# Rescheduling of the precomputed w_down quarter sums: part of the DRAM copy and accumulate DMAs moves from the early marks into the gate/up loop, one DMA per slot

A Trainium2 kernel in Tile, reviewed for correctness before it was run.

## The reference

~~~python
import numpy as np
import jax
import jax.numpy as jnp
from jax import lax
D_MODEL = 2048
BATCH = 1
SEQ = 512
DEPTH = 1
MEM_LEN = 256
EPS = 1e-6
NEG = -1e30
BIG = 1e30
NSA_HEADS = 8
NSA_KV_HEADS = 2
NSA_GROUP = NSA_HEADS // NSA_KV_HEADS
NSA_DK = 128
NSA_DV = 128
CMP_LEN = 32
CMP_STRIDE = 16
CMP_HIDDEN = 256
SEL_BLOCK = 64
SEL_TOP = 16
WINDOW = 512
NSA_QBLOCK = 64
GLA_HEADS = 4
GLA_DK = 128
GLA_DV = 256
GLA_GATE_RANK = 16
GLA_GATE_NORM = 16.0
GLA_CHUNK = 64
D_MIX = NSA_HEADS * NSA_DV + GLA_HEADS * GLA_DV
MEM_HEADS = 4
MEM_DH = 128
D_FF = -(-8 * D_MODEL // (3 * 256)) * 256
IN_SIZES = (
    NSA_HEADS * NSA_DK,
    NSA_KV_HEADS * NSA_DK, NSA_KV_HEADS * NSA_DV,
    NSA_KV_HEADS * NSA_DK, NSA_KV_HEADS * NSA_DV,
    NSA_KV_HEADS * NSA_DK, NSA_KV_HEADS * NSA_DV,
    3 * NSA_HEADS,
    GLA_HEADS * GLA_DK, GLA_HEADS * GLA_DK,
    GLA_HEADS * GLA_DV,
    GLA_GATE_RANK,
    GLA_HEADS * GLA_DV,
)
D_IN = sum(IN_SIZES)
kernel_name = 'hymba_nsa_gla_alibi_memory_block'
def rms_norm(u, g):
    uf = u.astype(jnp.float32)
    y = uf * lax.rsqrt(jnp.mean(uf * uf, axis=-1, keepdims=True) + EPS)
    return (y * g.astype(jnp.float32)).astype(u.dtype)
def alibi_slopes(n):
    return jnp.exp2(-8.0 * jnp.arange(1, n + 1, dtype=jnp.float32) / n)
def split_points():
    return np.cumsum(np.array(IN_SIZES))[:-1].tolist()
def nsa_mixer(q, k_cmp, v_cmp, k_slc, v_slc, k_win, v_win, gates,
              g_q, g_kc, g_ks, g_kw, pe_k, pe_v, w_ck1, w_ck2, w_cv1, w_cv2):
    f32 = jnp.float32
    B, T = q.shape[0], q.shape[1]
    HKV, G, QB = NSA_KV_HEADS, NSA_GROUP, NSA_QBLOCK
    n_cmp = (T - CMP_LEN) // CMP_STRIDE + 1
    n_sel = T // SEL_BLOCK
    n_top = min(SEL_TOP, n_sel)
    n_qb = T // QB
    ratio = SEL_BLOCK // CMP_STRIDE
    lead = CMP_LEN // CMP_STRIDE - 1
    tok = jnp.arange(n_cmp)[:, None] * CMP_STRIDE + jnp.arange(CMP_LEN)[None, :]
    def compress(u, pe, w1, w2):
        blk = u[:, tok] + pe[None, None, :, None, :]
        blk = blk.transpose(0, 1, 3, 2, 4).reshape(B, n_cmp, HKV, -1)
        return (jax.nn.silu(blk @ w1) @ w2).transpose(0, 2, 1, 3)
    kc = rms_norm(compress(k_cmp, pe_k, w_ck1, w_ck2), g_kc)
    vc = compress(v_cmp, pe_v, w_cv1, w_cv2)
    cmp_end = jnp.arange(n_cmp) * CMP_STRIDE + (CMP_LEN - 1)
    cmp_mid = jnp.arange(n_cmp).astype(f32) * CMP_STRIDE + 0.5 * (CMP_LEN - 1)
    r = np.arange(ratio + lead)
    st = CMP_STRIDE * (r - lead)
    ov = jnp.asarray((np.minimum(st + CMP_LEN, SEL_BLOCK) - np.maximum(st, 0)) / CMP_STRIDE, f32)
    sel_idx = jnp.arange(n_sel)[:, None] * ratio + jnp.asarray(r)[None, :]
    ksb = rms_norm(k_slc, g_ks).reshape(B, n_sel, SEL_BLOCK, HKV, NSA_DK).transpose(0, 3, 1, 2, 4)
    vsb = v_slc.reshape(B, n_sel, SEL_BLOCK, HKV, NSA_DV).transpose(0, 3, 1, 2, 4)
    pad_t = ((0, 0), (0, 0), (WINDOW, 0), (0, 0))
    kwp = jnp.pad(rms_norm(k_win, g_kw).transpose(0, 2, 1, 3), pad_t)
    vwp = jnp.pad(v_win.transpose(0, 2, 1, 3), pad_t)
    slopes = alibi_slopes(NSA_HEADS).reshape(HKV, G)
    sl5 = slopes[None, :, :, None, None]
    sl6 = slopes[None, :, :, None, None, None]
    jb = jnp.arange(n_sel)
    bi = jnp.arange(B)[:, None, None, None]
    hi = jnp.arange(HKV)[None, :, None, None]
    qn = rms_norm(q, g_q) * (NSA_DK ** -0.5)
    qs = qn.reshape(B, n_qb, QB, HKV, G, NSA_DK).transpose(1, 0, 3, 4, 2, 5)
    gs = gates.reshape(B, n_qb, QB, HKV, G, 3).transpose(1, 0, 3, 4, 2, 5)
    def block(args):
        c, qb, gb = args
        t = c * QB + jnp.arange(QB)
        s = jnp.einsum('bkgtd,bknd->bkgtn', qb, kc).astype(f32)
        vis = t[:, None] >= cmp_end[None, :]
        s = jnp.where(vis, s - sl5 * (t[:, None].astype(f32) - cmp_mid[None, :]), NEG)
        p = jax.nn.softmax(s, axis=-1)
        p = jnp.where(jnp.any(vis, axis=-1)[:, None], p, 0.0)
        o_cmp = jnp.einsum('bkgtn,bknd->bkgtd', p.astype(vc.dtype), vc)
        imp = jnp.pad(p.sum(2), ((0, 0), (0, 0), (0, 0), (lead, lead)))
        imp = jnp.einsum('bktjr,r->bktj', imp[..., sel_idx], ov)
        cur = (t // SEL_BLOCK)[:, None]
        forced = (jb == 0) | (jb == cur) | (jb == cur - 1)
        score = jnp.where(forced, BIG, jnp.where(jb <= cur, imp, NEG))
        top_s, top_i = lax.top_k(score, n_top)
        ks_g = ksb[bi, hi, top_i]
        vs_g = vsb[bi, hi, top_i]
        pos = top_i[..., None] * SEL_BLOCK + jnp.arange(SEL_BLOCK)
        tt = t[:, None, None]
        ok = (top_s > 0.5 * NEG)[..., None] & (pos <= tt)
        s = jnp.einsum('bkgtd,bktnsd->bkgtns', qb, ks_g).astype(f32)
        s = jnp.where(ok[:, :, None], s - sl6 * (tt - pos).astype(f32)[:, :, None], NEG)
        p = jax.nn.softmax(s.reshape(s.shape[:4] + (-1,)), axis=-1).reshape(s.shape)
        o_slc = jnp.einsum('bkgtns,bktnsd->bkgtd', p.astype(vs_g.dtype), vs_g)
        kw = lax.dynamic_slice_in_dim(kwp, c * QB, QB + WINDOW, axis=2)
        vw = lax.dynamic_slice_in_dim(vwp, c * QB, QB + WINDOW, axis=2)
        pos_w = c * QB - WINDOW + jnp.arange(QB + WINDOW)
        dw = t[:, None] - pos_w[None, :]
        okw = (dw >= 0) & (dw < WINDOW) & (pos_w >= 0)[None, :]
        s = jnp.einsum('bkgtd,bksd->bkgts', qb, kw).astype(f32)
        s = jnp.where(okw, s - sl5 * dw.astype(f32), NEG)
        p = jax.nn.softmax(s, axis=-1)
        o_win = jnp.einsum('bkgts,bksd->bkgtd', p.astype(vw.dtype), vw)
        return gb[..., 0:1] * o_cmp + gb[..., 1:2] * o_slc + gb[..., 2:3] * o_win
    out = lax.map(block, (jnp.arange(n_qb), qs, gs))
    return out.transpose(1, 0, 4, 2, 3, 5).reshape(B, T, NSA_HEADS, NSA_DV)
def gla_mixer(q, k, v, log_a):
    B, T, H, DK = q.shape
    DV = v.shape[-1]
    C = GLA_CHUNK
    n = T // C
    def chunks(u):
        return u.astype(jnp.float32).reshape(B, n, C, H, -1).transpose(1, 0, 3, 2, 4)
    causal = jnp.tril(jnp.ones((C, C), bool))[:, :, None]
    def step(S, inp):
        qc, kc, vc, ac = inp
        b = jnp.cumsum(ac, axis=2)
        decay = jnp.exp(jnp.where(causal, b[:, :, :, None, :] - b[:, :, None, :, :], -jnp.inf))
        attn = jnp.einsum('bhid,bhjd,bhijd->bhij', qc, kc, decay)
        o = (jnp.einsum('bhij,bhjv->bhiv', attn, vc)
             + jnp.einsum('bhid,bhdv->bhiv', qc * jnp.exp(b), S))
        b_end = b[:, :, -1:, :]
        S = (S * jnp.exp(b_end[:, :, 0, :, None])
             + jnp.einsum('bhjd,bhjv->bhdv', kc * jnp.exp(b_end - b), vc))
        return S, o
    S0 = jnp.zeros((B, H, DK, DV), jnp.float32)
    _, o = lax.scan(step, S0, (chunks(q), chunks(k), chunks(v), chunks(log_a)))
    return o.transpose(1, 0, 3, 2, 4).reshape(B, T, H, DV)
def hybrid_layer(x, mem, g_mix, w_in, b_nsa_gate, g_q, g_kc, g_ks, g_kw, pe_k, pe_v,
                 w_ck1, w_ck2, w_cv1, w_cv2, g_nsa_out, w_gk2, b_gk, g_gla_out, w_out,
                 g_cross, g_mem, w_cq, w_ck, w_cv, g_cq, g_ck, w_co, g_ffn, w_gu, w_down):
    B, T, _ = x.shape
    M = mem.shape[1]
    h = rms_norm(x, g_mix)
    (q, k_c, v_c, k_s, v_s, k_w, v_w, g_logit,
     q_l, k_l, v_l, a_l, r_l) = jnp.split(h @ w_in, split_points(), axis=-1)
    def heads(u, nh):
        return u.reshape(B, T, nh, -1)
    hkv = NSA_KV_HEADS
    gates = jax.nn.sigmoid(g_logit + b_nsa_gate).reshape(B, T, NSA_HEADS, 3)
    o_nsa = nsa_mixer(heads(q, NSA_HEADS), heads(k_c, hkv), heads(v_c, hkv), heads(k_s, hkv),
                      heads(v_s, hkv), heads(k_w, hkv), heads(v_w, hkv), gates,
                      g_q, g_kc, g_ks, g_kw, pe_k, pe_v, w_ck1, w_ck2, w_cv1, w_cv2)
    o_nsa = rms_norm(o_nsa, g_nsa_out).reshape(B, T, -1)
    log_a = jax.nn.log_sigmoid((a_l @ w_gk2 + b_gk).astype(jnp.float32)) / GLA_GATE_NORM
    o_gla = gla_mixer(heads(q_l, GLA_HEADS) * (GLA_DK ** -0.5), heads(k_l, GLA_HEADS),
                      heads(v_l, GLA_HEADS), heads(log_a, GLA_HEADS))
    o_gla = rms_norm(o_gla, g_gla_out).astype(x.dtype).reshape(B, T, -1) * jax.nn.silu(r_l)
    x = x + jnp.concatenate([o_nsa, o_gla], axis=-1) @ w_out
    hq = rms_norm(x, g_cross)
    hm = rms_norm(mem, g_mem)
    cq = rms_norm((hq @ w_cq).reshape(B, T, MEM_HEADS, MEM_DH), g_cq) * (MEM_DH ** -0.5)
    ck = rms_norm((hm @ w_ck).reshape(B, M, MEM_HEADS, MEM_DH), g_ck)
    cv = (hm @ w_cv).reshape(B, M, MEM_HEADS, MEM_DH)
    s = jnp.einsum('bthd,bmhd->bhtm', cq, ck).astype(jnp.float32)
    p = jax.nn.softmax(s, axis=-1).astype(cv.dtype)
    x = x + jnp.einsum('bhtm,bmhd->bthd', p, cv).reshape(B, T, -1) @ w_co
    hf = rms_norm(x, g_ffn)
    gg, uu = jnp.split(hf @ w_gu, 2, axis=-1)
    return x + (jax.nn.silu(gg) * uu) @ w_down
def setup_inputs(seed: int = 0) -> dict:
    key = jax.random.key(seed)
    keys = iter(jax.random.split(key, 40))
    L = DEPTH
    def nrm(shape, scale):
        return scale * jax.random.normal(next(keys), shape, jnp.float32)
    def gain(n):
        return 1.0 + nrm((L, n), 0.05)
    return {
        'x': nrm((BATCH, SEQ, D_MODEL), 1.0),
        'mem': nrm((BATCH, MEM_LEN, D_MODEL), 1.0),
        'g_mix': gain(D_MODEL),
        'w_in': nrm((L, D_MODEL, D_IN), D_MODEL ** -0.5),
        'b_nsa_gate': nrm((L, 3 * NSA_HEADS), 0.1),
        'g_q': gain(NSA_DK),
        'g_kc': gain(NSA_DK),
        'g_ks': gain(NSA_DK),
        'g_kw': gain(NSA_DK),
        'pe_k': nrm((L, CMP_LEN, NSA_DK), 0.5),
        'pe_v': nrm((L, CMP_LEN, NSA_DV), 0.5),
        'w_ck1': nrm((L, CMP_LEN * NSA_DK, CMP_HIDDEN), (CMP_LEN * NSA_DK) ** -0.5),
        'w_ck2': nrm((L, CMP_HIDDEN, NSA_DK), CMP_HIDDEN ** -0.5),
        'w_cv1': nrm((L, CMP_LEN * NSA_DV, CMP_HIDDEN), (CMP_LEN * NSA_DV) ** -0.5),
        'w_cv2': nrm((L, CMP_HIDDEN, NSA_DV), CMP_HIDDEN ** -0.5),
        'g_nsa_out': gain(NSA_DV),
        'w_gk2': nrm((L, GLA_GATE_RANK, GLA_HEADS * GLA_DK), GLA_GATE_RANK ** -0.5),
        'b_gk': nrm((L, GLA_HEADS * GLA_DK), 0.1),
        'g_gla_out': gain(GLA_DV),
        'w_out': nrm((L, D_MIX, D_MODEL), D_MIX ** -0.5),
        'g_cross': gain(D_MODEL),
        'g_mem': gain(D_MODEL),
        'w_cq': nrm((L, D_MODEL, MEM_HEADS * MEM_DH), D_MODEL ** -0.5),
        'w_ck': nrm((L, D_MODEL, MEM_HEADS * MEM_DH), D_MODEL ** -0.5),
        'w_cv': nrm((L, D_MODEL, MEM_HEADS * MEM_DH), D_MODEL ** -0.5),
        'g_cq': gain(MEM_DH),
        'g_ck': gain(MEM_DH),
        'w_co': nrm((L, MEM_HEADS * MEM_DH, D_MODEL), (MEM_HEADS * MEM_DH) ** -0.5),
        'g_ffn': gain(D_MODEL),
        'w_gu': nrm((L, D_MODEL, 2 * D_FF), D_MODEL ** -0.5),
        'w_down': nrm((L, D_FF, D_MODEL), D_FF ** -0.5),
    }
def reference(x, mem, g_mix, w_in, b_nsa_gate, g_q, g_kc, g_ks, g_kw, pe_k, pe_v,
              w_ck1, w_ck2, w_cv1, w_cv2, g_nsa_out, w_gk2, b_gk, g_gla_out, w_out,
              g_cross, g_mem, w_cq, w_ck, w_cv, g_cq, g_ck, w_co, g_ffn, w_gu, w_down):
    for l in range(DEPTH):
        x = hybrid_layer(x, mem, g_mix[l], w_in[l], b_nsa_gate[l], g_q[l], g_kc[l], g_ks[l],
                         g_kw[l], pe_k[l], pe_v[l], w_ck1[l], w_ck2[l], w_cv1[l], w_cv2[l],
                         g_nsa_out[l], w_gk2[l], b_gk[l], g_gla_out[l], w_out[l],
                         g_cross[l], g_mem[l], w_cq[l], w_ck[l], w_cv[l], g_cq[l], g_ck[l],
                         w_co[l], g_ffn[l], w_gu[l], w_down[l])
    return x
_drawn_inputs = setup_inputs
def setup_inputs(seed=0):
    import zlib
    import numpy as np
    out = dict(_drawn_inputs(seed))
    spreads = {}
    factors = {'b_nsa_gate': 3.769,
     'g_q': 2.798,
     'g_kc': 7.227,
     'g_ks': 4.789,
     'g_kw': 4.935,
     'b_gk': 3.853,
     'g_gla_out': 3.239,
     'g_cross': 8.0,
     'g_mem': 8.0,
     'g_cq': 8.0,
     'g_ck': 8.0,
     'g_ffn': 8.0}
    for name, (base, spread) in spreads.items():
        noise = np.random.default_rng([zlib.crc32(name.encode()), seed]).standard_normal(out[name].shape)
        drawn = base * np.exp(spread * noise) if base else spread * noise
        out[name] = jnp.asarray(drawn.astype(out[name].dtype))
    for name, factor in factors.items():
        out[name] = (out[name] * factor).astype(out[name].dtype)
    return out
~~~

## The kernel before

This version passed the check below.

Parts that the change does not touch are left out, as marked.

~~~python
import math
from contextlib import ExitStack
import numpy as np
import concourse.bass as bass
import concourse.tile as tile
from concourse import mybir
from concourse._compat import with_exitstack
F32 = mybir.dt.float32
F32R = mybir.dt.float32r
U32 = mybir.dt.uint32
AF = mybir.ActivationFunctionType
OP = mybir.AluOpType
AX = mybir.AxisListType
T = 512
D = 2048
KT = D // 128
MEM = 256
NT = T // 128
D_FF = 5632
NF = D_FF // 128
KP = KT // 2
NB = D_FF // 512
AHEAD = 150
EVICT = 170
NK = NF // 2
NH = 8
GH = 4
GATE_NORM = 16.0
EPS = 1e-6
HEAD_SCALE = 128.0 ** -0.5
LEVELS = (64, 32, 16, 8, 4, 2, 1)
UM = {s: 128 + 128 * n for n, s in enumerate(LEVELS)}
POFF = (0, 128, 384, 768)
PTB = 1
MIX_ORDER = (0, 1, 4, 5, 2, 3, 8, 9, 10, 11, 12, 6, 13, 14, 15, 7)
IN_ORDER = (1, 2, 8, 3, 9, 4, 10, 5, 11, 6, 12, 7, 13)
TOFF = (0, 512, 896, 1152)
W_SUM, W_NORM, W_LEVEL = 3, 2, 2
LAG = 3
SUMS = ((80, 190, 16), (222, 268, 4), (298, 388, 14), (440, 546, 10))
SV = {}
_n = 0
for _name, _w in (("g_mix", 16), ("g_cross", 16), ("g_mem", 16), ("g_ffn", 16), ("g_q", 1), ("g_kc", 1),
                  ("g_ks", 1), ("g_kw", 1), ("g_nsa", 1), ("g_gla", 2), ("b_gk", 4), ("g_cq", 1), ("g_ck", 1),
                  ("b_gate", 24), ("pe_k", 32), ("pe_v", 32), ("eps", 1), ("one", 1), ("valid", 4)):
    SV[_name] = (_n, _n + _w)
    _n += _w
NSV = _n
@with_exitstack
def hybrid_block(ctx: ExitStack, tc: tile.TileContext, x_t, mem_t, sv, cmat, umask, w_a, w_r67, w_v, w_vg, w_v3,
                 w_vsw, w_gk2, w_c1, w_c2, w_out, w_cq, w_ck, w_cv, w_co, w_gu, w_down, y_t):
    nc = tc.nc
    V, S, G, PE = nc.vector, nc.scalar, nc.gpsimd, nc.tensor
    const = ctx.enter_context(tc.tile_pool(name="const", bufs=1))
    held = ExitStack()
    pool_b = held.enter_context(tc.tile_pool(name="sbb", bufs=1))
    first = ExitStack()
    pool = first.enter_context(tc.tile_pool(name="sba", bufs=1, side="right"))
    LATE = {"X", "P", "PH", "PL", "Q", "n", "e", "st", "ss", "sm", "mn", "cf"}
    dram = ctx.enter_context(tc.tile_pool(name="dram", bufs=8, space=bass.MemoryType.DRAM))
    psp = ctx.enter_context(tc.tile_pool(name="ps", bufs=1, space=bass.MemoryType.PSUM))
    def sb(shape, tag, bufs, dt=F32):
        return (pool_b if tag in LATE else pool).tile(shape, dt, name=tag, tag=tag, bufs=bufs)
    def small(tag, bufs):
        return sb([128, 32], tag, bufs)
    def triple(tag):
        return small(tag, 2)[:, :3 * NT].rearrange("p (a i) -> p a i", i=NT)
    for tag, n, bufs in (("wh", 1024, 3), ("wl", 1024, 3), ("w", 1024, 2)):
        sb([128, n], tag, bufs, F32 if tag == "w" else F32R)
    def bank(tag):
        return psp.tile([128, 512], F32, name=tag, tag=tag, bufs={"mm": 3, "s": 2, "t": 2, "o": 1}[tag])
    BUFS = {"X": 32, "KV": 12, "M": 4, "Q": 4, "st": 4, "e": 2, "q1": 2, "n": 3, "on": 3, "rs": 1, "ss": 1}
    def row(tag, dt=F32):
        return sb([128, 512], tag, BUFS[tag], dt)
    last_mm = [None]
    def mm(*args, **kw):
        last_mm[0] = PE.matmul(*args, **kw)
    class Flows:
        def __init__(self):
            self.now, self.live, self.marks = 0, [], []
        def start(self, gen):
            f = [0, gen]
            self.live.append(f)
            self.step(f)
        def step(self, f):
            try:
                f[0] = self.now + next(f[1])
            except StopIteration:
                self.live.remove(f)
        def tick(self):
            self.now += 1
            while self.marks and self.marks[0][0] <= self.now:
                self.marks.pop(0)[1]()
            for f in list(self.live):
                if f[0] <= self.now:
                    self.step(f)
        def until(self, ready):
            while not ready():
                self.tick()
        def drain(self):
            self.until(lambda: not self.live)
    flows = Flows()
    td = [dram.tile([128, 2048], F32, name="td", tag="td", bufs=NK) for kp in range(NK)]
    def add_quarters(j, accumulate):
        dst = [td[i % NK][:, 1024 * (i // NK):1024 * (i // NK) + 1024] for i in (j, j - NK)]
        def go():
            if accumulate:
                i = G.dma_start(dst[0], dst[1] if j >= NK else w_down[1, j], accum_op=OP.add, max_dma_last_dim=2048)
            else:
                i = G.dma_start(dst[0], w_down[0 if j >= NK else 3, j % NK])
            tc.add_manual_dep(i.ins, last_mm[0].ins.name,
                              mybir.DependencyInfo(mybir.DependencyClass.Sync, mybir.DependencyReason.DATA),
                              reason="in its turn")
        return go
    sums = [add_quarters(j, k) for j in range(2 * NK) for k in range(2)]
    for a, b, n in SUMS:
        flows.marks += [(a + i * (b - a) // (2 * n), sums.pop(0)) for i in range(2 * n)]
    def split(hi, lo, src, gain=None):
        if gain is None:
            return S.copy(hi, src), V.tensor_sub(lo, src, hi)
        return (S.activation(hi, src, AF.Copy, scale=gain),
                V.scalar_tensor_tensor(lo, src, gain, hi, op0=OP.mult, op1=OP.subtract))
    last_cast = [None]
    def split_row(src, gain=None, tag="X"):
        pair = row(tag, F32R), row(tag, F32R)
        last_cast[0] = split(*pair, src, gain)[0]
        return pair
    class Weights:
        def __init__(self, src, cols, cut=1024, ahead=400, raws=(), step=1024):
            self.src, self.cols, self.cut, self.step, self.raws, self.parts = src, cols, cut, step, raws, []
            self.done = False
            if ahead:
                with tc.high_priority(offset=ahead):
                    while len(self.parts) * cut < cols:
                        self.load()
        def load(self):
            a = len(self.parts) * self.cut
            n = min(self.cut, self.cols - a)
            if self.raws:
                raw = sb([128, 1280], *self.raws[len(self.parts)])
            else:
                raw = sb([128, 1024], "w", 2)
            hi, lo = sb([128, 1024], "wh", 3, F32R), sb([128, 1024], "wl", 3, F32R)
            for b in range(0, n, self.step):
                c = slice(b, min(b + self.step, n))
                nc.sync.dma_start(raw[:, c], self.src[:, a + c.start:a + c.stop])
                split(hi[:, c], lo[:, c], raw[:, c])
            self.parts.append((hi, lo))
        def __call__(self, a, n):
            if a // self.cut == len(self.parts):
                self.load()
            hi, lo = self.parts[a // self.cut]
            c = a % self.cut
            return hi[:, c:c + n], lo[:, c:c + n]
    def mm3(ps, lhs, rhs, start, stop, again=False):
        mm(ps, lhs[0], rhs[0], start=start, stop=False, skip_group_check=again)
        mm(ps, lhs[0], rhs[1], start=False, stop=False, skip_group_check=again)
        mm(ps, lhs[1], rhs[0], start=False, stop=stop, skip_group_check=again)
    def part(pair, a, n):
        return pair[0][:, a:a + n], pair[1][:, a:a + n]
    held_vecs = const.tile([128, 192], F32, name="vecs")
    vecs = held_vecs[:, :NSV]
    ident = const.tile([128, 128], F32, name="ident")
    cm = pool.tile([128, 640], F32, name="cm")
    nc.sync.dma_start(vecs, sv)
    S.preload_act_table_set("natural_log_exp_and_others")
    ones_r = pool.tile([128, 128], F32R, name="ones_r")
# ... lines 168 to 172 left out
    ones = pool.tile([128, 64], F32, name="ones")
# ... lines 174 to 183 left out
    g_q, g_cq = gains[:, 0:1], gains[:, 1:2]
    def inv_rms(dst, src, n, tmp):
        S.activation(dst, src, AF.Ln, bias=eps, scale=1.0 / n)
        S.activation(dst, dst, AF.Exp, scale=-0.5)
        S.activation(tmp, dst, AF.Square)
        V.scalar_tensor_tensor(tmp, src, n * EPS, tmp, op0=OP.add, op1=OP.mult)
        V.tensor_scalar(tmp, tmp, -0.5 / n, 1.5, op0=OP.mult, op1=OP.add)
        V.tensor_mul(dst, dst, tmp)
    def column_sums(sq, cols=T, tag="n", ps="s", wait=1, ahead=0):
# ... lines 193 to 205 left out
    def token_norm_col(ss, n, tiles, more=None):
# ... lines 207 to 211 left out
        rc = const.tile([128, 8], F32, name="rc", tag="rc", bufs=4)[:, :tiles]
        inv_rms(rc, ps[:, :tiles], n, const.tile([128, 32], F32, name="rt", tag="rt", bufs=1)[:, :tiles])
        return rc
    def head_norm(ps, rs, gain, dst, cols=T):
        q1 = row("q1")[:, :cols]
        if len(rs.shape) == 3:
            V.tensor_mul(q1.rearrange("p (a n) -> p a n", a=2), ps.rearrange("p (a n) -> p a n", a=2), rs)
        else:
# ... lines 220 to 230 left out
    def wide(dt=F32):
        return sb([128, 544], "KS", 4, dt)
    def project(w, src, cols=T, m=128):
        ps = bank("mm")
        for kt in range(len(src)):
            mm3(ps[:m, :cols], w(m * kt, m), src[kt], start=kt == 0, stop=kt == len(src) - 1)
            if kt % (2 * T // cols) == 1:
                flows.tick()
        return ps[:m, :cols]
    def natural(src, lhs, cols, n, before=None, after=None, tags=("mm", "mm", "o", "mm"), fine=False):
        acc = [bank(tags[i]) for i in range(n)]
        for kq in range(4):
            if before:
                before(kq)
            if fine and kq == 0:
                w = Weights(src[kq], 4 * cols, ahead=0, raws=(("P", 2), ("P", 2)), step=512)
            else:
                w = Weights(src[kq], 4 * cols, 1024 // cols * cols, 20 if fine and kq == 1 else 400)
            for k in range(4):
                kt = 4 * kq + k
# ... lines 251 to 267 left out
    def spill(t):
        d = dram.tile([128, 512], F32, name="spill")
# ... lines 270 to 289 left out
    def x_ahead(kq):
        while kq and len(xg) < min(4 * kq + 4, KT):
            load_x(len(xg))
        if kq == 3:
            flows.start(x_norm())
    def x_lhs(kt, i):
        if kt == len(xg):
            load_x(kt)
        return part(xg[kt], 128 * i, 128)
# ... lines 299 to 316 left out
    gates = pool.tile([128, NT, 24], F32, name="gates")
    def in_tile(n):
        return project(Weights(w_a[n], 2048), xg)
    def gate_logits(acc):
# ... lines 321 to 325 left out
        for i in range(NT):
            r = rc[:, i:i + 1]
            for c in range(0, 96, 32):
                V.tensor_scalar(al[:, i, c:c + 16], acc[i][:, :16], r, None, op0=OP.mult)
            V.scalar_tensor_tensor(gates[:, i], acc[i][:, 16:40], r, vecs[:, a:a + 24], op0=OP.mult, op1=OP.add)
        yield 1
        S.activation(gates, gates, AF.Exp, scale=-1.0)
        V.tensor_scalar(gates, gates, 1.0, None, op0=OP.add)
        V.reciprocal(gates, gates)
        gcmp = gates.rearrange("p i (h b) -> p i h b", b=3)[:, :, :, 0]
# ... lines 336 to 350 left out
    fold = pool.tile([128, 64], F32, name="fold")
# ... lines 352 to 359 left out
    def gla_head(h, qk):
# ... lines 361 to 368 left out
        la = row("q1")
        V.tensor_scalar(la, pz, b, 0.0, op0=OP.add, op1=OP.min)
        V.tensor_sub(la, la, t1)
        for j in range(0, T, 64):
            V.tensor_tensor_scan(c[:, j:j + 64], ones, la[:, j:j + 64], 0.0, op0=OP.mult, op1=OP.add)
        ends = small("ends", 2)
        e64, e128 = ends[:, :8], ends[:, 8:12]
        c8 = c.rearrange("p (n s) -> p n s", s=64)
        V.tensor_copy(e64, c8[:, :, 63])
        V.tensor_sub(u.rearrange("p (n s) -> p n s", s=64), e64[:, :, None].to_broadcast([128, 8, 64]), c8)
        while len(qk) < 2:
            yield 1
        q, k = qk
# ... lines 382 to 411 left out
        def prepare(s):
# ... lines 413 to 415 left out
            if s >= 64:
                src = [t.rearrange("p (n t s) -> p n t s", t=2, s=s) for t in (u, c)]
            if s > 64:
                e = e64 if s == 128 else e128
# ... lines 420 to 428 left out
            elif s < 64:
                c3 = c.rearrange("p (n s) -> p n s", s=2 * s)
                far = bank("t")
                V.tensor_sub(far.rearrange("p (n s) -> p n s", s=2 * s), c3,
                             c3[:, :, s - 1:s].to_broadcast([128, T // (2 * s), 2 * s]))
                src = [far.rearrange("p (n t s) -> p n t s", t=2, s=s)] * 2
                sign = -1.0
            S.activation(e4[:, :, 0], src[0][:, :, 0], AF.Exp, scale=sign / GATE_NORM)
            if s > 64:
                S.activation(e4[:, :, 1], src[1][:, :, 1], AF.Exp, scale=1.0 / GATE_NORM)
            else:
                to, of = (t.rearrange("p (a u n t s) -> p a u n t s", a=2, u=2, t=2, s=s)
# ... lines 441 to 510 left out
    def compress_blocks(us, pe, lu):
# ... lines 512 to 516 left out
        for kv in range(2):
            src = us[kv].rearrange("p (n l) -> p l n", l=16)
            V.tensor_add(blk[:, :, 32 * kv:32 * kv + 31], src[:, l0:l0 + 8, n0:n0 + 31], p8)
        halves = []
        for a in range(0, 8, 4):
# ... lines 522 to 538 left out
    def compress_end(acc):
# ... lines 540 to 545 left out
        S.activation(h1, pre, AF.Exp, scale=-1.0)
        V.tensor_scalar(h1, h1, 1.0, None, op0=OP.add)
        V.reciprocal(h1, h1)
        V.tensor_mul(h1, pre, h1)
# ... lines 550 to 568 left out
    vc = pool.tile([96, 256], F32R, name="vc")
    done = set()
    def finish(gen, name):
        yield from gen
        done.add(name)
    def compressed_keys(acc):
        ht = yield from compress_end(acc)
# ... lines 576 to 611 left out
    def nsa_head(h, ps):
# ... lines 613 to 640 left out
        def visible(i, s):
            V.scalar_tensor_tensor(pc[:, i], cdist[:, 32 * i:32 * i + 32], sl[:, i:i + 1], s, op0=OP.mult, op1=OP.add)
        def weigh_blocks():
            V.tensor_reduce(mn[:, 0, :], pc, axis=AX.X, op=OP.min)
# ... lines 645 to 658 left out
        for b in range(2):
            p = sb([128, 1280], "P", 2)
            ps_.append(p)
            for i in range(NT):
# ... lines 663 to 675 left out
                m = mn[:, 1 + b, i:i + 1]
                V.tensor_tensor_reduce(pi, s, pi, scale=1.0, scalar=3e38, op0=OP.add, op1=OP.min, accum_out=m)
                V.tensor_mul(m, m, sc[:, i:i + 1])
                S.activation(pi, pi, AF.Exp, bias=m, scale=neg[:, i:i + 1], accum_out=sm[:, 1 + b, i:i + 1])
# ... lines 680 to 682 left out
            scale(b)
        done.add(("s", h))
        while "vc" not in done or h and ("a", h - 1) not in done:
            yield 1
# ... lines 687 to 693 left out
        for b in range(2):
# ... lines 695 to 715 left out
            weigh(NT - 1)
        done.add(("a", h))
        t = row("st" if h < 4 else "M")
        S.copy(t, o)
# ... lines 720 to 861 left out
    for m in range(KT):
        ps = begun[m] if m < 2 else project(Weights(w_out[m], 2048), mixp)
        added = V.tensor_add(xs[m], ps, xs[m])
        if m % 2 == 0:
            x1d.append(dram.tile([128, 1024], F32, name="x1", tag="x1", bufs=KP))
# ... lines 867 to 880 left out
    def cross_norm(ss):
        yield 1
        r = token_norm_col(ss, D, NT)
        r2 = const.tile([128, 8], F32, name="rc", tag="rc", bufs=4)[:, :4]
# ... lines 885 to 943 left out
    pool1 = ctx.enter_context(tc.tile_pool(name="sb1", bufs=1, side="right", reuse_waits="tile"))
    BUFS2 = {"T2": 8, "raw": 3, "qh": 5, "ql": 4, "PA": 16, "PB": 16, "C": 8, "hT": 1}
    COLS2 = {"raw": 2048, "qh": 1024, "ql": 1024, "PB": 1280}
    def sb1(tag, dt=F32):
        return pool1.tile([128, COLS2.get(tag, 512)], dt, name=tag, tag=tag, bufs=BUFS2[tag])
    for tag in ("T2", "raw", "qh", "ql"):
        sb1(tag)
    pool1.tile([128, 24], F32, name="pad")
    done_split = [None]
    def split_cols(raw, a, n):
        hi, lo = sb1("qh", F32R), sb1("ql", F32R)
        done_split[0] = split(hi[:, :n], lo[:, :n], raw[:, a:a + n])
        return hi, lo
    def wide_weights(src, ahead, queue):
        with tc.high_priority(offset=ahead):
            raw = sb1("raw")
            w = []
            for a in (0, 1024):
                queue.dma_start(raw[:, a:a + 1024], src[:, a:a + 1024])
                w.append(split_cols(raw, a, 1024))
        return lambda a, n: part(w[a // 1024], a % 1024, n)
# ... lines 965 to 1032 left out
    pool2 = ctx.enter_context(tc.tile_pool(name="sb2", bufs=1, reuse_waits="tile"))
    def sb2(tag, dt=F32):
        return pool2.tile([128, COLS2.get(tag, 512)], dt, name=tag, tag=tag, bufs=BUFS2[tag])
# ... lines 1036 to 1038 left out
    for g in x1d:
        if len(x1) < 8:
            for c in (0, 512):
                t = sb2("PA")
# ... lines 1043 to 1050 left out
    ss, ssd = sb2("hT"), dram.tile([128, 512], F32, name="ss", tag="ss", bufs=1)
# ... lines 1052 to 1089 left out
    def add_tile(m):
# ... lines 1091 to 1097 left out
        if m % 4 == 0:
            x2d.append(dram.tile([128, 2048], F32, name="x2", tag="x2", bufs=4))
# ... lines 1100 to 1103 left out
        if m == 1:
            G.dma_start(ssd, sq)
        elif m:
            G.dma_start(ssd if m % 2 else ss, sq, accum_op=OP.add)
    kept = [None] * KP
    def weights_1(n, kp):
        raw = sb1("raw")
        nc.sync.dma_start(raw[:, :1536], w_gu[n, kp, :, 512:2048])
        V.tensor_sub(raw[:, 0:1024], raw[:, 0:1024], raw[:, 512:1536])
        a = split_cols(raw, 0, 1024)
        V.tensor_add(raw[:, 1536:2048], raw[:, 0:512], raw[:, 1024:1536])
        kept[kp] = sb1("T2")
        S.copy(kept[kp], raw[:, 1536:2048])
        b = split_cols(raw, 1024, 1024)
        return part(b, 512, 512), part(b, 0, 512), part(a, 0, 512), part(a, 512, 512)
    def weights_2(n, kp):
        raw = sb1("raw")
        nc.sync.dma_start(raw[:, :1024], w_gu[n, kp, :, 0:1024])
        V.tensor_sub(raw[:, 1024:1536], raw[:, 0:512], kept[kp])
        a = split_cols(raw, 0, 1024)
        b = split_cols(raw, 1024, 512)
        return part(a, 0, 512), part(b, 0, 512), part(a, 512, 512)
    def weights_a(kp):
        p = kp + LAG
        with tc.high_priority(offset=60):
            if p >= KP:
                if p not in both_raw:
                    both_raw[p] = raw = sb1("raw")
                    for i in range(2):
                        if kp + i < KP:
                            nc.sync.dma_start(raw[:, 1024 * i:1024 * i + 512], w_gu[0, kp + i, :, 1536:2048])
                            nc.sync.dma_start(raw[:, 1024 * i + 512:1024 * i + 1024], w_gu[0, kp + i, :, 0:512])
                            both_raw[p + i] = raw
                a = split_cols(both_raw[p], 1024 * ((p - KP) % 2), 1024)
            else:
                a = split_cols(both_raw[p], 1024, 1024)
        return part(a, 0, 512), part(a, 512, 512)
    splits_b = {}
    def weights_b(n, kp):
        raw = sb1("raw")
        nc.sync.dma_start(raw[:, :1536], w_gu[n, kp, :, 512:2048])
        V.tensor_sub(raw[:, 0:1024], raw[:, 0:1024], raw[:, 512:1536])
        a = split_cols(raw, 0, 1024)
        V.tensor_add(raw[:, 1536:2048], raw[:, 0:512], raw[:, 1024:1536])
        kept[kp] = sb1("T2")
        S.copy(kept[kp], raw[:, 1536:2048])
        b = split_cols(raw, 1536, 512)
        splits_b[kp] = done_split[0]
        return part(b, 0, 512), part(a, 0, 512), part(a, 512, 512)
    def weights_c(n, kp):
        raw = sb1("raw")
        nc.sync.dma_start(raw[:, :1024], w_gu[n, kp, :, 0:1024])
        V.tensor_sub(raw[:, 0:512], raw[:, 0:512], kept[kp])
        a = split_cols(raw, 0, 1024)
        return part(a, 0, 512), part(a, 512, 512)
    def product(banks, kp, a, w, start, stop, again):
        for i in range(2):
            mm3(banks[i], factor(kp, a, i), w, start=start, stop=stop, again=again)
    PHASE_1 = (4, 0, 5, 3)
    PHASE_2 = (1, 2, 6)
    def phase(load, banks, plan, middle, last, fresh, ahead, extra, fence=()):
        ws = {}
        def weights(kp):
            with tc.high_priority(offset=AHEAD if kp > 1 else ahead), ExitStack() as behind:
                if kp == 2:
                    for i in fence:
                        behind.enter_context(tc.issue_after(i.ins))
                ws[kp] = load(kp)
        for kp in range(2):
            weights(kp)
        for p, a in enumerate(plan):
            for kp in range(2):
                product(banks[p], kp, a, ws[kp][p], fresh and kp == 0, False, not fresh)
        for kp in range(2, KP):
            weights(kp)
            for p in last if kp == KP - 1 else middle:
                product(banks[p], kp, plan[p], ws[kp][p], False, kp == KP - 1, not fresh)
            for go in extra.get(kp, ()):
                go()
    GRP = [range(g, min(g + 2, NB)) for g in range(0, NB, 2)]
    hd = [dram.tile([128, 7 * 512 * len(g)], F32, name="h", tag=f"h{g[0]}", bufs=1) for g in GRP]
    def turn(hs, n, k, tag="s"):
        def go():
            ps = [bank(tag), bank(tag)]
            for f in range(2):
                c = 256 * k + 128 * f
                for i in range(NT):
                    PE.transpose(ps[f][:, 128 * i:128 * i + 128], hs[i][:, c:c + 128], ident)
            e, o, a, b = [sb1("T2") for _ in range(4)]
            S.copy(e, ps[0])
            S.copy(o, ps[1])
            x, y = slice(0, 256), slice(256, 512)
            V.tensor_sub(a[:, x], e[:, y], o[:, y])
            V.tensor_sub(b[:, x], e[:, x], e[:, y])
            V.tensor_sub(a[:, y], a[:, x], e[:, x])
            V.tensor_add(b[:, y], o[:, x], a[:, y])
            d = hd[n // 2].rearrange("q (p c) -> q p c", p=7)
            c = 512 * (n % 2) + 256 * k
            S.dma_start(d[:, 0, c:c + 256], e[:, x])
            for p, t in ((1, o), (3, a), (5, b)):
                S.dma_start(d[:, p:p + 2, c:c + 256], t.rearrange("q (p c) -> q p c", p=2))
        return go
    first_banks = [bank("t"), bank("t")], [bank("s"), bank("s")]
    def first_products(kp, w):
        for i, banks in enumerate(first_banks):
            product(banks, kp, i, w[i], kp == 0, kp == KP - 1, False)
    for p in range(KP):
        if 1 <= p < KP - 1:
            ws.append(co_weights(p + 1))
        if p >= LAG:
            w = weights_a(p - LAG)
        for m in (2 * p, 2 * p + 1):
            add_tile(m)
        if p >= LAG:
            first_products(p - LAG, w)
        if 0 < p < KP - 1:
            form_sums(p - 1)
    for kp in range(KP - LAG, KP):
        first_products(kp, weights_a(kp))
    tw = {(step, kp): dram.tile([128, 1024], F32, name="tw", tag="tw", bufs=8) for kp in range(4) for step in (1, 3)}
    def make_sum(step, kp):
        def go():
            a, b = (w_down[0, kp], w_down[1, kp]) if step == 1 else (w_down[2, kp], td[kp][:, 1024:])
            i = G.dma_start(tw[step, kp], a)
            tc.add_manual_dep(i.ins, last_mm[0].ins.name,
                              mybir.DependencyInfo(mybir.DependencyClass.Sync, mybir.DependencyReason.DATA),
                              reason="in its turn")
            G.dma_start(tw[step, kp], b, accum_op=OP.add, max_dma_last_dim=2048)
        return go
    ready_made = [make_sum(*k) for k in tw]
    rc2 = []
    gate = []
    hs = None
    fence = ()
    for n in range(NB):
        if n == 0:
            b1, bp = first_banks
            u, c11 = [sb2("C") for _ in range(2)], [sb2("C") for _ in range(2)]
            with tc.high_priority(offset=2 * EVICT):
                for i in range(2):
                    fa = S.copy(u[i], b1[i])
                for i in range(2):
                    fv = V.tensor_add(c11[i], u[i], bp[i])
            bu, b2, b3 = [bank("mm"), bank("mm")], [bank("mm"), bank("o")], [bank("t"), bank("t")]
            def last_sums():
                with tc.high_priority(offset=AHEAD):
                    for kp in (KP - 2, KP - 1):
                        with tc.issue_after(splits_b[kp - KP + 3][0].ins), tc.issue_after(splits_b[kp - KP + 3][1].ins):
                            form_sums(kp)
            phase(lambda kp: weights_b(n, kp), (bu, b2, b3), (4, 5, 3), (1, 2, 0), (0, 1, 2), True, 40,
                  {2: [last_sums]}, (fa, fv))
        else:
            b1 = c11 = [bank("mm"), bank("mm")]
            bu = [bank("s"), bank("s")]
            b2 = [bank("t"), bank("t")]
            b3 = [bank("mm"), bank("o")]
            phase(lambda kp: weights_1(n, kp), (bu, b1, b2, b3), PHASE_1, (2, 3, 1, 0), (1, 0, 2, 3), True, AHEAD, {},
                  fence)
            u = [sb2("C") for _ in range(2)]
        c22 = [sb2("C") for _ in range(2)]
        with tc.high_priority(offset=EVICT):
            for i in range(2):
                if n:
                    fa = S.copy(u[i], b1[i])
                V.tensor_add(u[i], u[i], bu[i])
            for i in range(2):
                V.tensor_add(c22[i], u[i], b2[i])
            for i in range(2):
                fv = V.tensor_add(c22[i], c22[i], b3[i])
        extra = {}
        if hs:
            extra = {2: [turn(hs, n - 1, 0)], 4: [turn(hs, n - 1, 1)], 6: [lambda: gate.append(last_mm[0])]}
            if ready_made:
                extra[5] = [ready_made.pop(0)]
        if n == 0:
            def scales():
                ss2 = sb2("C")
                G.dma_start(ss2, ssd)
                rc2.append(token_norm_col(ss, D, NT, ss2))
            phase(lambda kp: weights_c(n, kp), (b2, b3), (2, 6), (0, 1), (0, 1), False, AHEAD, {3: [scales]}, (fv,))
            rc2 = rc2[0]
        else:
            phase(lambda kp: weights_2(n, kp), (b1, b2, b3), PHASE_2, (1, 0, 2), (0, 1, 2), False, AHEAD, extra,
                  (fa, fv))
        g1, g2 = [sb2("C") for _ in range(2)], [sb2("C") for _ in range(2)]
        with tc.high_priority(offset=EVICT):
            for i in range(2):
                fa = S.activation(g1[i], c11[i], AF.Silu, scale=rc2[:, i:i + 1])
            for i in range(2):
                V.tensor_add(g2[i], u[i], b2[i])
            for i in range(2):
                fv = V.tensor_add(u[i], u[i], b3[i])
        fence = fa, fv
        for i in range(2):
            S.activation(g2[i], g2[i], AF.Silu, scale=rc2[:, 2 + i:3 + i])
        for i in range(2):
            V.scalar_tensor_tensor(g1[i], u[i], rc2[:, i:i + 1], g1[i], op0=OP.mult, op1=OP.mult)
        for i in range(2):
            V.scalar_tensor_tensor(g2[i], c22[i], rc2[:, 2 + i:3 + i], g2[i], op0=OP.mult, op1=OP.mult)
        hs = g1 + g2
    STEPS = ((6,), (0, 3), (4, 5), (1, 2))
    quad = [(i, j) for i in range(2) for j in range(2)]
    groups, dw = {}, {}
    SPLIT_AT = {(1, 3): (1, 6)}
    for s in (1, 2, 3):
        SPLIT_AT[s, 4], SPLIT_AT[s, 5] = (s, 10), (s, 14)
        if s > 1:
            SPLIT_AT[s, 0], SPLIT_AT[s, 1], SPLIT_AT[s, 2], SPLIT_AT[s, 3] = (s - 1, 18), (s, 2), (s, 4), (s, 6)
    h_raw = {}
    def split_h(step, g):
        n = 512 * len(GRP[g])
        for a in STEPS[step]:
            hi, lo = sb2("PB", F32R), sb2("PB", F32R)
            split(hi[:, :n], lo[:, :n], h_raw.pop((a, g))[:, :n])
            groups[a, g] = hi, lo
    def load_h(step, g):
        n = 512 * len(GRP[g])
        for a in STEPS[step]:
            raw = h_raw[a, g] = sb2("PB")
            i = G.dma_start(raw[:, :n], hd[g][:, a * n:a * n + n])
            if step == 0 and g in (2, 3):
                tc.add_manual_dep(i.ins, gate[-1].ins.name,
                                  mybir.DependencyInfo(mybir.DependencyClass.Sync, mybir.DependencyReason.DATA),
                                  reason="in its turn")
        if (step, g) not in SPLIT_AT:
            split_h(step, g)
    def late_splits(step, kp):
        for (s, g), at in SPLIT_AT.items():
            if at == (step, kp):
                with tc.issue_after(done_split[0][0].ins), tc.issue_after(done_split[0][1].ins):
                    split_h(s, g)
    def load_w(step, kp):
        with tc.high_priority(offset=AHEAD):
            raw = sb1("raw")
            x, y = raw[:, :1024], raw[:, 1024:]
            if step == 0:
                nc.sync.dma_start(x, w_down[3, kp])
                nc.sync.dma_start(y, w_down[3, kp + 1])
            elif step == 1:
                nc.sync.dma_start(x, w_down[0, kp])
                nc.sync.dma_start(y, tw.get((1, kp), w_down[1, kp]))
            elif step == 2:
                nc.sync.dma_start(raw, td[kp])
                x, y = y, x
            else:
                nc.sync.dma_start(x, w_down[2, kp])
                nc.sync.dma_start(y, tw.get((3, kp), td[kp][:, 1024:]))
            w = [split_cols(raw, 0, 1024)]
            if step % 2 and (step, kp) not in tw:
                V.tensor_add(y, x, y)
            w.append(split_cols(raw, 1024, 1024))
            if step == 2:
                w.reverse()
            if step == 0:
                dw[0, kp], dw[0, kp + 1] = w[:1], w[1:]
            else:
                dw[step, kp] = w
    def down_product(step, r, kp, which):
        a, c = STEPS[step][r], 256 * (kp % 4)
        fresh = (step, r) != (2, 0)
        for x in which:
            i, j = quad[x]
            mm3(banks[r][x], part(groups[a, kp // 4], c + 128 * i, 128), part(dw[step, kp][r], 512 * j, 512),
                start=fresh and kp == 0, stop=kp == NK - 1, again=not fresh)
    res = {}
    def turn_x2(m, raw):
        b, j = m // 8, m % 8 // 4
        if m % 8 == 0:
            res[1, b] = [sb1("T2") for _ in range(4)]
            if b:
                res[0, b] = [sb2("C") for _ in range(4)]
            else:
                res[0, b] = [sb2("PA") for _ in range(4)]
        ps = bank("t")
        for i in range(NT):
            c = 512 * (m % 4) + 128 * i
            PE.transpose(ps[:, 128 * i:128 * i + 128], raw[:, c:c + 128], ident)
        for i in range(NT):
            S.copy(res[i // 2, b][2 * (i % 2) + j][:, 128 * (m % 4):128 * (m % 4) + 128], ps[:, 128 * i:128 * i + 128])
    def store(x, a, b):
        i, j = quad[x]
        c = 1024 * b + 512 * j
        nc.sync.dma_start(y_t[2 * a + i, :, c:c + 512], res[a, b][x])
    def gather(op, a, b, src, x, last=False, halves=False):
        if halves:
            i, j = quad[x]
            for c, queue in ((0, nc.sync), (256, nc.scalar)):
                op(res[a, b][x][:, c:c + 256], res[a, b][x][:, c:c + 256], src[x][:, c:c + 256])
                n = 1024 * b + 512 * j + c
                queue.dma_start(y_t[2 * a + i, :, n:n + 256], res[a, b][x][:, c:c + 256])
            return
        op(res[a, b][x], res[a, b][x], src[x])
        if last:
            store(x, a, b)
# ... lines 1398 to 1401 left out
    ADD, SUB = V.tensor_add, V.tensor_sub
    SETS = ("mm", "o", "t", "t"), ("s", "s", "mm", "mm")
    banks = [None, [bank(t) for t in SETS[1]]]
    for g in range(len(GRP) - 2):
        load_h(0, g)
    for step, plan in enumerate(STEPS):
        rs_ = range(len(plan))
        if step == 0:
            banks[0] = banks[1]
# ... lines 1411 to 1416 left out
        for kp in range(NK):
# ... lines 1418 to 1438 left out
            if step == 0 and kp in (5, 11):
                load_h(0, len(GRP) - (2 if kp == 5 else 1))
            if step < 3 and kp % 4 == 3:
                load_h(step + 1, kp // 4)
        if step < 3:
            load_h(step + 1, len(GRP) - 1)
        with tc.high_priority(offset=EVICT):
            if step == 0:
# ... lines 1447 to 1460 left out
_OUT = (4, 128, 2048)
# ... lines 1462 to 1486 left out
def _pack(inputs):
# ... lines 1488 to 1529 left out
    wgu = np.ascontiguousarray(np.stack([g4[:, 1, :, 0], g4[:, 1, :, 1], g4[:, 0, :, 1], g4[:, 0, :, 0]], axis=2)
                               .transpose(3, 0, 1, 2, 4)).reshape(NB, KP, 128, 2048)
    dn = a["w_down"][0]
    wdn = np.ascontiguousarray(dn.reshape(NK, 2, 128, 2, 1024).transpose(1, 3, 0, 2, 4)).reshape(4, NK, 128, 1024)
    co = np.ascontiguousarray(a["w_co"][0].reshape(4, 128, KP, 256).transpose(2, 1, 0, 3)).reshape(KP, 128, 1024)
    cm, um = _constants()
    return {
# ... lines 1537 to 1544 left out
        "w_out": _a_tiles(a["w_out"][0].reshape(KT, 128, D)[list(MIX_ORDER)].reshape(D, D)), "w_cq": _a_tiles(a["w_cq"][0]), "w_ck": _b_group(a["w_ck"][0]),
        "w_cv": _b_group(a["w_cv"][0]), "w_co": co, "w_gu": wgu, "w_down": wdn,
    }
def kernel(**inputs):
# ... lines 1549 to 1552 left out
    args = [nc.dram_tensor(k, v.shape, mybir.dt.from_np(v.dtype), kind="ExternalInput").ap()
            for k, v in arrays.items()]
    args.append(nc.dram_tensor("out_0_dram", _OUT, F32, kind="ExternalOutput").ap())
# ... lines 1556 to 1560 left out
~~~

## The change

The kernel prepares sums of `w_down` quarters in DRAM (`td`, `tw`) with a copy DMA followed by an accumulating DMA. This version thins the early schedule in `SUMS`, so that the last twelve `td` sums move to the gate/up phase, where DMA bandwidth is less contended. There the remaining `td` work and the `tw` sums form one list, `ready_made`, with each copy and each accumulate as its own entry. Four entries are issued per trip of the `n` loop, each tied to the latest matmul so that it runs in its turn.

~~~diff
--- before.py
+++ after.py
@@ -36,9 +36,10 @@
 IN_ORDER = (1, 2, 8, 3, 9, 4, 10, 5, 11, 6, 12, 7, 13)
 TOFF = (0, 512, 896, 1152)
 W_SUM, W_NORM, W_LEVEL = 3, 2, 2
 LAG = 3
-SUMS = ((80, 190, 16), (222, 268, 4), (298, 388, 14), (440, 546, 10))
+SUMS = ((80, 190, 16), (222, 268, 4), (298, 311, 2), (323, 388, 10))
+LATE_SUMS = 12
 SV = {}
 _n = 0
 for _name, _w in (("g_mix", 16), ("g_cross", 16), ("g_mem", 16), ("g_ffn", 16), ("g_q", 1), ("g_kc", 1),
                   ("g_ks", 1), ("g_kw", 1), ("g_nsa", 1), ("g_gla", 2), ("b_gk", 4), ("g_cq", 1), ("g_ck", 1),
@@ -1220,18 +1221,21 @@
             form_sums(p - 1)
     for kp in range(KP - LAG, KP):
         first_products(kp, weights_a(kp))
     tw = {(step, kp): dram.tile([128, 1024], F32, name="tw", tag="tw", bufs=8) for kp in range(4) for step in (1, 3)}
-    def make_sum(step, kp):
+    def make_sum(step, kp, accumulate):
         def go():
-            a, b = (w_down[0, kp], w_down[1, kp]) if step == 1 else (w_down[2, kp], td[kp][:, 1024:])
-            i = G.dma_start(tw[step, kp], a)
+            src = ((w_down[0, kp], w_down[1, kp]) if step == 1 else (w_down[2, kp], td[kp][:, 1024:]))[accumulate]
+            if accumulate:
+                i = G.dma_start(tw[step, kp], src, accum_op=OP.add, max_dma_last_dim=2048)
+            else:
+                i = G.dma_start(tw[step, kp], src)
             tc.add_manual_dep(i.ins, last_mm[0].ins.name,
                               mybir.DependencyInfo(mybir.DependencyClass.Sync, mybir.DependencyReason.DATA),
                               reason="in its turn")
-            G.dma_start(tw[step, kp], b, accum_op=OP.add, max_dma_last_dim=2048)
         return go
-    ready_made = [make_sum(*k) for k in tw]
+    assert len(sums) == 2 * LATE_SUMS
+    ready_made = sums + [make_sum(*k, accumulate) for k in tw for accumulate in range(2)]
     rc2 = []
     gate = []
     hs = None
     fence = ()
@@ -1272,10 +1276,11 @@
                 fv = V.tensor_add(c22[i], c22[i], b3[i])
         extra = {}
         if hs:
             extra = {2: [turn(hs, n - 1, 0)], 4: [turn(hs, n - 1, 1)], 6: [lambda: gate.append(last_mm[0])]}
-            if ready_made:
-                extra[5] = [ready_made.pop(0)]
+            for kp in (1, 3, 5, 7):
+                if ready_made:
+                    extra[kp] = extra.get(kp, []) + [ready_made.pop(0)]
         if n == 0:
             def scales():
                 ss2 = sb2("C")
                 G.dma_start(ss2, ssd)
~~~

## The check

The check is the build for the chip, then a run in the instruction-level simulator with its race detector on. The run must end, and the outputs must be finite and agree with the reference within bounds. The ways it can end:

A. it passes
B. a data race: two accesses to the same memory (SBUF, PSUM or DRAM) that nothing orders, a PSUM bank conflict among them
C. a semaphore race: a wait that different increments can meet, or an increment or clear that is not ordered with a wait and can change what the wait sees
D. deadlock or hang: instructions wait on each other for ever, whether the build finds the cycle, the simulator stops, or the run times out
E. NaN or inf turns up in an output or on the way
F. wrong values: finite, but they differ from the reference by more than the check allows
G. a read of memory that was never written or still holds another tile's data, or an access out of bounds
H. the build refuses the kernel: no space, an operand or instruction that the hardware rules do not allow, or a check of the builder such as low-precision accumulation
I. the chip stops the program with an error

## The review, before the run

**Counts.** `SUMS` now covers 16 + 4 + 2 + 10 = 32 sums, which is 64 marks. `sums` starts with 2 · 22 · 2 = 88 closures, so 24 remain and `assert len(sums) == 2 * LATE_SUMS` holds. `ready_made` has 24 + 8 · 2 = 40 entries. `hs` is set for n = 1..10, and four pops per trip make 40. The list empties exactly.

**Are the popped closures called?** This place deserves the least trust. The new loop uses `for kp in (1, 3, 5, 7)`. The dictionary goes to `phase`, whose only call site for it is inside `for kp in range(2, KP):`, as `for go in extra.get(kp, ()): go()`.

With KT = 16, KP is 8, so only keys 2..7 are looked up. Trips 0 and 1 are handled before that loop, in `for kp in range(2): weights(kp)` and the paired products, and neither consults `extra`. `extra[1]` is popped from `ready_made` and never run. The old keys 2, 4, 5 and 6 were all in range.

**What is lost.** The entries at key 1 are indices 0, 4, 8, ..., 36.
- Indices 0, 4, ..., 20 are the k = 0 copies of j = 32, 34, 36, 38, 40, 42. Those fill `td[10]`, `td[12]`, ..., `td[20]`, columns 1024:2048, from `w_down[0]`.
- Indices 24, 28, 32, 36 are the plain copies into `tw[1, 0]` to `tw[1, 3]`.

Every lost entry is the initialising copy, and its accumulate partner at key 3 still runs.

**Consequence.** At n = 1, kp = 3, the accumulate adds `td[10][:, :1024]` onto `td[10][:, 1024:]`, which nothing wrote. An accumulating DMA reads its destination before writing it (the Trainium skill, "DMA: Bandwidth & Descriptors"). The simulator fills unwritten memory with NaN, so NaN plus a finite weight is NaN.

The `tw[1, kp]` tiles are spoiled in the same way. Step 1 reads them through `tw.get((1, kp), w_down[1, kp])`, splits them and multiplies them into `banks`. Steps 2 and 3 read the bad `td` halves. NaN therefore reaches `y_t` unless the simulator stops earlier. With zero-filled memory the result would be finite but would lack `w_down[0]`.

**Checked and sound.**
- Marks stay in ascending order (80..190, 222..268, 298..311, 323..388), so popping from the front still works, and they end earlier than before.
- Order of copy and accumulate: both touch the same DRAM tile, so Tile orders them when both exist.
- `tw[3, kp]` needs `td[0..3][:, 1024:]`. These are j = 22..25, still in the early marks, and both `tw[3, kp]` entries run because their indices are never multiples of 4.
- Readers of late `td` tiles come in steps 2 and 3 of the down projection, after the loop.
- Slots: 22 `td` tiles in 22 buffers and 8 `tw` tiles in 8. No slot is reused.
- The manual dependency points at an already issued matmul, so no cycle arises on the GpSimd queue.
- PSUM banks, SBUF tags, shapes and the `max_dma_last_dim` arguments are unchanged.

**Which symptom comes first.** The cause is a read of DRAM that was never written. Because such memory holds NaN rather than being refused, the likely report is a non-finite value. A tool that names the uninitialised read itself would give G.

Chances: A 2%, B 1%, C 1%, D 1%, E 50%, F 7%, G 34%, H 4%, I 0%.

Forecast: E

## The result

The version produced NaN or inf.

~~~text
NonfiniteError: tw_9387 has 131072 nan elements, 100%
~~~

## The repair

A later version passed the same check. Against the failing version:

~~~diff
--- before.py
+++ after.py
@@ -1229,18 +1229,20 @@
                 i = G.dma_start(tw[step, kp], src, accum_op=OP.add, max_dma_last_dim=2048)
             else:
                 i = G.dma_start(tw[step, kp], src)
             tc.add_manual_dep(i.ins, last_mm[0].ins.name,
                               mybir.DependencyInfo(mybir.DependencyClass.Sync, mybir.DependencyReason.DATA),
                               reason="in its turn")
         return go
     assert len(sums) == 2 * LATE_SUMS
     ready_made = sums + [make_sum(*k, accumulate) for k in tw for accumulate in range(2)]
+    def two_sums():
+        return {kp: [ready_made.pop(0)] for kp in (3, 7) if ready_made}
     rc2 = []
     gate = []
     hs = None
     fence = ()
     for n in range(NB):
         if n == 0:
             b1, bp = first_banks
             u, c11 = [sb2("C") for _ in range(2)], [sb2("C") for _ in range(2)]
             with tc.high_priority(offset=2 * EVICT):
@@ -1255,37 +1257,35 @@
                         with tc.issue_after(splits_b[kp - KP + 3][0].ins), tc.issue_after(splits_b[kp - KP + 3][1].ins):
                             form_sums(kp)
             phase(lambda kp: weights_b(n, kp), (bu, b2, b3), (4, 5, 3), (1, 2, 0), (0, 1, 2), True, 40,
                   {2: [last_sums]}, (fa, fv))
         else:
             b1 = c11 = [bank("mm"), bank("mm")]
             bu = [bank("s"), bank("s")]
             b2 = [bank("t"), bank("t")]
             b3 = [bank("mm"), bank("o")]
-            phase(lambda kp: weights_1(n, kp), (bu, b1, b2, b3), PHASE_1, (2, 3, 1, 0), (1, 0, 2, 3), True, AHEAD, {},
+            phase(lambda kp: weights_1(n, kp), (bu, b1, b2, b3), PHASE_1, (2, 3, 1, 0), (1, 0, 2, 3), True, AHEAD, two_sums(),
                   fence)
             u = [sb2("C") for _ in range(2)]
         c22 = [sb2("C") for _ in range(2)]
         with tc.high_priority(offset=EVICT):
             for i in range(2):
                 if n:
                     fa = S.copy(u[i], b1[i])
                 V.tensor_add(u[i], u[i], bu[i])
             for i in range(2):
                 V.tensor_add(c22[i], u[i], b2[i])
             for i in range(2):
                 fv = V.tensor_add(c22[i], c22[i], b3[i])
         extra = {}
         if hs:
             extra = {2: [turn(hs, n - 1, 0)], 4: [turn(hs, n - 1, 1)], 6: [lambda: gate.append(last_mm[0])]}
-            for kp in (1, 3, 5, 7):
-                if ready_made:
-                    extra[kp] = extra.get(kp, []) + [ready_made.pop(0)]
+            extra.update(two_sums())
         if n == 0:
             def scales():
                 ss2 = sb2("C")
                 G.dma_start(ss2, ssd)
                 rc2.append(token_norm_col(ss, D, NT, ss2))
             phase(lambda kp: weights_c(n, kp), (b2, b3), (2, 6), (0, 1), (0, 1), False, AHEAD, {3: [scales]}, (fv,))
             rc2 = rc2[0]
         else:
             phase(lambda kp: weights_2(n, kp), (b1, b2, b3), PHASE_2, (1, 0, 2), (0, 1, 2), False, AHEAD, extra,
~~~

## Which parts matter

Each of these was run through the same check:

- only the part of the repair at lines 1238 to 1238 (from `rc2 = []`) of the failing version: produced NaN or inf, as before
- the repair without its part at lines 1264 to 1264 (from `phase(lambda kp: weights_1(n, kp), (bu, b1, b2, b3), PHASE_1, (2, 3, 1`) of the failing version: produced NaN or inf, as before
- the repair without its part at lines 1280 to 1282 (from `for kp in (1, 3, 5, 7):`) of the failing version: produced NaN or inf, as before

## Why

The fault is the key list in the new scheduling loop, read against the loop that consumes it. The change fills `extra` with `for kp in (1, 3, 5, 7):`. The dictionary goes to `phase`, which looks it up only inside `for kp in range(2, KP):` through `for go in extra.get(kp, ()):`. `KP = KT // 2` is 8, so keys 2 to 7 are looked up. The closure under key 1 is popped from `ready_made`, stored, and never called.

`ready_made` has 24 + 16 = 40 entries, and `hs` is set for n = 1 to 10, so each trip pops four. Entries 0, 4, 8, ..., 36 land under key 1. In both halves of the list a copy precedes its accumulate, so even positions are copies, and all ten lost entries are copies. Entries 0, 4, ..., 20 are the copies for j = 32, 34, ..., 42, which begin the second halves of `td[10]`, `td[12]`, ..., `td[20]`. Entries 24, 28, 32 and 36 are the copies into `tw[1, 0]` to `tw[1, 3]`.

Their accumulates sit under key 3 and do run. Each adds onto bytes that nothing wrote, which the simulator holds as NaN. A `tw` tile is `[128, 1024]`, or 131072 elements, and both DMAs cover all of it. That matches "131072 nan elements, 100%".

The first `td` accumulate belongs to n = 1 and the first `tw[1, 0]` accumulate to n = 7, yet the tool names a `tw` tile. This fits a report raised when a plain load reads the tile. Step 1 loads `tw[1, kp]` through `nc.sync.dma_start(y, tw.get((1, kp), w_down[1, kp]))`, before step 2 loads the bad `td` tiles. That point of reporting is an inference. The printed text also does not say which of the four tiles is `tw_9387`.

The repair defines `two_sums`, which pops two entries under keys 3 and 7, both inside the range. It is used twice per trip: in the `weights_1` phase, which had `{}`, and in the `weights_2` phase through `extra.update(two_sums())`. Four entries per trip over ten trips issue all 40, each copy directly before its accumulate. This cures the fault, because the missing writes now happen.

The runs of parts show that this repair needs both uses:
- The definition alone changes nothing, since nothing calls it.
- Without the change at line 1264, only the second phase pops, which issues 20 of 40 entries. All `tw` entries are at position 24 or later, so those tiles are never written and are still read.
- Without the change at lines 1280 to 1282, six entries are popped per trip until the list runs out (four on the seventh trip) and the third goes to key 1. Entries 2, 8, 14, 20, 26, 32 and 38 are lost. All are copies, among them those of `tw[3, 0]`, `tw[1, 2]` and `tw[3, 3]`.

No line of the repair is unrelated. A smaller change would keep one phase and use four keys within 2 to 7, such as 3, 5, 6 and 7; not run.

## On a chip

Yes, this would do harm on a chip. By the code, ten sums never receive their `w_down[0]` copy, and the Trainium skill page "DMA: Bandwidth & Descriptors" says an accumulating DMA reads its destination, so leftover DRAM bytes would take the place of that term. The output would then be wrong, with no error that anything shown would raise; what those bytes hold is not shown.

## The review in hindsight

The review was right in both cause and letter. The deciding step was to stop at the call site: it checked the keys `(1, 3, 5, 7)` against `for kp in range(2, KP):` and found that key 1 is never looked up. A count of pops alone would have looked clean, since the list empties exactly. It then mapped the lost positions and found that every one is an initialising copy.

One detail was left open. The review rightly put the first bad accumulate at n = 1 on `td[10]`, and it allowed that the simulator might stop before `y_t`, but it did not say which tile a report would name; the tool named a `tw` tile. The review had quoted the `tw.get` load of step 1 and placed the bad `td` reads in steps 2 and 3, so it could have named `tw` as the first spoiled tile that a plain load reads.

## What to carry to other kernels

When work is handed over as closures in a dictionary keyed by a loop index, compare the keys with the range of the loop that looks them up; an entry under a key that the loop never looks up is dropped without an error. Count the closures that are called, not only those taken off the list. When an initialising copy and its accumulate become separate entries, check that no schedule can lose the first and keep the second, since an accumulating DMA reads its destination.
